# A change to a kernel

A Trainium2 kernel in raw Bass. Each change is traced through the code before it is run; then its result is given, and at the end why.

## The inputs

From the reference program:

~~~python
D_MODEL = 1024
BATCH = 1
SEQ = 1024
DEPTH = 1
CHUNK = 64
N_MEM = 256
EPS = 1e-6
GDN_HEADS = 4
GDN_DK = 128
GDN_DV = 128
CONV_K = 4
DSA_HEADS = 8
DSA_HD = 64
IDX_HEADS = 16
IDX_HD = 64
TOPK_MAX = 256
XA_HEADS = 4
XA_HD = 128
D_FF = ((8 * D_MODEL + 3 * 256 - 1) // (3 * 256)) * 256
GDN_KEY_DIM = GDN_HEADS * GDN_DK
GDN_VAL_DIM = GDN_HEADS * GDN_DV
GDN_CONV_CH = 2 * GDN_KEY_DIM + GDN_VAL_DIM
DSA_DIM = DSA_HEADS * DSA_HD
IDX_Q_DIM = IDX_HEADS * IDX_HD
IN_SPLITS = (GDN_CONV_CH, GDN_VAL_DIM, GDN_HEADS, GDN_HEADS,
             DSA_DIM, DSA_DIM, DSA_DIM, IDX_Q_DIM, IDX_HD, IDX_HEADS)
D_IN = GDN_CONV_CH + GDN_VAL_DIM + 2 * GDN_HEADS + 3 * DSA_DIM + IDX_Q_DIM + IDX_HD + IDX_HEADS
D_MIX = GDN_VAL_DIM + DSA_DIM
XA_DIM = XA_HEADS * XA_HD
kernel_name = "hybrid_gdn_dsa_memxattn_block"
_drawn_inputs = setup_inputs
def setup_inputs(seed: int = 0) -> dict:
    key = jax.random.key(seed)
    ks = jax.random.split(key, 24)
    f32 = jnp.float32
    def dense(k, fan_in, fan_out):
        return jax.random.normal(k, (DEPTH, fan_in, fan_out), f32) * fan_in ** -0.5
    def gain(k, n):
        return 1.0 + 0.02 * jax.random.normal(k, (DEPTH, n), f32)
    x = jax.random.normal(ks[0], (BATCH, SEQ, D_MODEL), f32)
    mem = jax.random.normal(ks[1], (BATCH, N_MEM, D_MODEL), f32)
    dt = jnp.exp(jax.random.uniform(ks[6], (DEPTH, GDN_HEADS), f32, np.log(1e-3), np.log(1e-1)))
    return {
        "x": x,
        "mem": mem,
        "g_mix": gain(ks[2], D_MODEL),
        "w_in": dense(ks[3], D_MODEL, D_IN),
        "conv_w": jax.random.normal(ks[4], (DEPTH, CONV_K, GDN_CONV_CH), f32) * CONV_K ** -0.5,
        "a_log": jnp.log(jax.random.uniform(ks[5], (DEPTH, GDN_HEADS), f32, 1.0, 16.0)),
        "dt_bias": dt + jnp.log(-jnp.expm1(-dt)),
        "g_gdn_out": gain(ks[7], GDN_DV),
        "g_q_dsa": gain(ks[8], DSA_HD),
        "g_k_dsa": gain(ks[9], DSA_HD),
        "w_out": dense(ks[10], D_MIX, D_MODEL),
        "g_xattn": gain(ks[11], D_MODEL),
        "g_mem": gain(ks[12], D_MODEL),
        "w_xq": dense(ks[13], D_MODEL, XA_DIM),
        "w_xkv": dense(ks[14], D_MODEL, 2 * XA_DIM),
        "g_xq": gain(ks[15], XA_HD),
        "g_xk": gain(ks[16], XA_HD),
        "w_xo": dense(ks[17], XA_DIM, D_MODEL),
        "g_ffn": gain(ks[18], D_MODEL),
        "w_gu": dense(ks[19], D_MODEL, 2 * D_FF),
        "w_down": dense(ks[20], D_FF, D_MODEL),
    }
def setup_inputs(seed=0):
    import zlib
    import numpy as np
    out = dict(_drawn_inputs(seed))
    spreads = {}
    factors = {'g_gdn_out': 6.555,
     'g_q_dsa': 8.0,
     'g_k_dsa': 8.0,
     'g_xattn': 8.0,
     'g_mem': 8.0,
     'g_xq': 8.0,
     'g_xk': 8.0,
     'g_ffn': 4.264}
    for name, (base, spread) in spreads.items():
        noise = np.random.default_rng([zlib.crc32(name.encode()), seed]).standard_normal(out[name].shape)
        drawn = base * np.exp(spread * noise) if base else spread * noise
        out[name] = __import__('jax').numpy.asarray(drawn.astype(out[name].dtype))
    for name, factor in factors.items():
        out[name] = (out[name] * factor).astype(out[name].dtype)
    return out
~~~

## The kernel

This version passes the check below. Parts that the changes do not touch are left out, as marked.

~~~python
from contextlib import ExitStack
import concourse.bass as bass
from concourse import mybir
F32 = mybir.dt.float32
F32R = mybir.dt.float32r
I32 = mybir.dt.int32
ALU = mybir.AluOpType
ACT = mybir.ActivationFunctionType
AX = mybir.AxisListType.X
P = 128
SEQ, D, N_MEM = 1024, 1024, 256
CHUNK = 64
KT = D // P
TT = SEQ // P
BANK = 512
HALVES = SEQ // BANK
EPS = 1e-6
GH, GD = 4, 128
SH, SD = 8, 64
IH = 16
TOPK = 256
XH = 4
D_FF = 2816
KB = 1024
BIG = 1e30
TAKEN = -3e38
N_SMALL = 88
C_QKV, C_Z, C_B, C_DQ, C_DK, C_DV, C_IQ, C_IK = 0, 1536, 2048, 2056, 2568, 3080, 3592, 4616
EOFF = [P * t * (t + 1) // 2 for t in range(TT + 1)]
RANKED = [7, 2, 3, 6, 5, 4]
NR = len(RANKED)
BITS = 32
FFG = D_FF // 256
RING = 3
# ... lines 35 to 45 stand in the diff
        ins.then_inc(self.sem, 1)
        return ins
    def wait(self, eng, name, rnd=0):
        eng.wait_ge(self.sem, self.value(name, rnd))
def chunks(n):
    return [(c, min(BANK, n - c)) for c in range(0, n, BANK)]
def build_layer(nc, x, mem, g_mix, w_in, conv_w, a_log, dt_bias, g_gdn_out, g_q_dsa, g_k_dsa, w_out,
                g_xattn, g_mem, w_xq, w_xkv, g_xq, g_xk, w_xo, g_ffn, w_gu, w_down, out):
    ctx = ExitStack()
    with ctx:
        base = (nc.sbuf_base + 63) // 64 * 64
        def at(name, shape, kb, dt=F32):
# ... lines 58 to 65 stand in the diff
        d_dram = nc.dram_tensor("dsa_spill", (12, P, SEQ), F32, kind="Internal").ap()
        cur = [0.0]
        def small(name, cols, dt=F32):
            t = at(name, [P, cols], cur[0], dt)
            cur[0] += (cols * 4 + 31) // 32 * 32 / KB
            return t
        ident = small("ident", P)
        Ublk = small("Ublk", P)
        Mblk = small("Mblk", P)
        Us = small("Us", CHUNK)
        Ms = small("Ms", CHUNK)
        I64 = small("I64", CHUNK)
        Lev = small("Lev", 6 * CHUNK)
        negdist = small("negdist", SEQ)
        gB = small("gB", D)
        half_ones = small("half_ones", 2 * P)
        onesw = small("onesw", 63)
# ... lines 83 to 90 left out
        count = small("count", 8)
# ... lines 92 to 114 left out
        assert cur[0] <= 20, cur[0]
# ... lines 116 to 120 left out
        X = at("X", [P, TT, D], 120)
# ... lines 122 to 134 left out
        kdec, vb, wTt = (blk[:, :, 2 * i * BANK:2 * (i + 1) * BANK] for i in range(3))
# ... lines 136 to 140 left out
        Am = at("Am", [P, BANK], 106)
        gam = at("gam", [P, 2, BANK], 108)
        dM = at("dM", [P, BANK], 112)
        gU = at("gU", [P, BANK], 114)
        S = at("S", [P, 2, BANK], 116)
# ... lines 146 to 199 left out
        assert PER % RING == 0
        ups, pairs, freed = {}, {}, []
        for n in range(N_FF):
            if N_OUT <= n < N_KV or n >= N_XO:
                pairs.setdefault(n - (n - N_OUT) % 2 if n < N_KV else n - (n - N_XO) % 2, len(pairs))
                freed.append(("pair" if n not in pairs else "first", len(pairs)))
# ... lines 206 to 238 left out
        class Norm:
            def __init__(self, tag, X, n, dst, ready, flip=0, last=None):
                self.X, self.n, self.dst, self.ready, self.flip = X, n, dst, ready, flip
                self.last = n if last is None else last
                self.ss, self.sd, self.rs, self.xn, self.tr, self.hi, self.lo = (
                    sem(f"{tag}_{x}") for x in ("ss", "sd", "rs", "xn", "tr", "hi", "lo"))
            def bank(self, t, j):
                return 2 * ((t + self.flip) % 2) + j + (4 if t >= self.last else 0)
        def dst_of(m, part, t, j):
            return m.dst[:, part, 4 * j:4 * j + 4, t * P:(t + 1) * P]
        def blocks(bank):
            return ps[:, bank, :].rearrange("p (k c) -> p k c", c=P)
        def norm_act(act, m, after=None):
            def evac(t):
                for j in range(2):
                    act.wait_ge(m.tr, 2 * t + j + 1)
                    act.activation(dst_of(m, 0, t, j), blocks(m.bank(t, j)), ACT.Copy).then_inc(m.hi, 1)
            for t in range(m.n):
# ... lines 257 to 259 left out
                act.activation(junk[:, t % 2, :], m.X[:, t, :], ACT.Square,
                               accum_out=ss[:, t:t + 1]).then_inc(m.ss, 1)
                act.wait_ge(m.ss, t + 1)
                act.activation(sd[:, t:t + 1], ss[:, t:t + 1], ACT.Sqrt, bias=eps_t[:, 0:1],
# ... lines 264 to 269 left out
        def norm_dve_lo(dve, m, t):
            for j in range(2):
                dve.wait_ge(m.hi, 2 * t + j + 1)
                dve.tensor_tensor(dst_of(m, 1, t, j), blocks(m.bank(t, j)),
                                  dst_of(m, 0, t, j).bitcast(F32), ALU.subtract).then_inc(m.lo, 1)
        def norm_pool_tile(pool, m, t, g_count):
# ... lines 276 to 280 left out
            link("p", pool, p_chain, pool.tensor_tensor(xn[:, t % 2, :], m.X[:, t, :], gB[:, :], ALU.mult))
            pool.wait_ge(m.rs, t + 1)
            pool.wait_ge(m.xn, t)
            pool.tensor_tensor(xn[:, t % 2, :], xn[:, t % 2, :], bc(rs[:, t:t + 1], [P, D]), ALU.mult).then_inc(m.xn, 1)
        def norm_dve_tile(dve, m, t, g_count):
            dve.wait_ge(m.sd, t + 1)
            dve.reciprocal(rs[:, t:t + 1], sd[:, t:t + 1]).then_inc(m.rs, 1)
            if m.last == m.n or t not in POOL_TILES:
# ... lines 289 to 295 left out
                dve.scalar_tensor_tensor(xn[:, t % 2, :], m.X[:, t, :], rs[:, t:t + 1], gB[:, :],
# ... lines 297 to 303 left out
        def norm_pe_tile(pe, m, t):
# ... lines 305 to 307 left out
            for j in range(2):
                for k in range(4):
                    mm = pe.transpose(ps[:, m.bank(t, j), k * P:(k + 1) * P],
# ... lines 311 to 315 left out
        def up_pe(pe, n, src, spans, ncol=P, between=None, second=None):
# ... lines 317 to 320 left out
            for half, (c, w) in enumerate(spans):
# ... lines 322 to 324 left out
                for k in range(KT):
                    hi, lo = (WS[:, n % RING, s, k * ncol:(k + 1) * ncol] for s in (0, 1))
                    pe.matmul(acc, lo, src[:, 0, k, c:c + w], start=(k == 0), stop=False)
                    pe.matmul(acc, hi, src[:, 1, k, c:c + w], start=False, stop=False)
                    mm = pe.matmul(acc, hi, src[:, 0, k, c:c + w], start=False, stop=(k == KT - 1))
# ... lines 330 to 334 left out
        def down_pe(pe, slots, split, blk, lhs, ready, after=None, third=None):
# ... lines 336 to 359 left out
        def down_dve(dve, blk, first=False, after=None):
            for o in range(16):
                t, h = o // 2, o % 2
                dve.wait_ge(down_out, blk + o + 1)
                if first:
# ... lines 365 to 367 left out
                xs = X[:, t, h * BANK:(h + 1) * BANK]
# ... lines 369 to 386 left out
            if slot < 12:
                return range(2 * slot, 2 * slot + 2)
            return range(24 + 40 * (slot - 12) // Z_SLOTS, 24 + 40 * (slot - 11) // Z_SLOTS)
        cols_ev = sem("cols_tr")
        cols_sb = sem("cols_sb")
        norm1 = Norm("n1", X, TT, HS, lambda e, t: e.wait_ge(x_in[t // 2], 16))
        nm_ss, nm_sd, nm_rs, nm_xn, nm_tr, nm_ev = (sem("nm_" + x) for x in ("ss", "sd", "rs", "xn", "tr", "ev"))
        kw_in = [sem("kw_in0"), sem("kw_in1")]
        kv_done, kv_ev = sem("kv_done"), sem("kv_evac")
        gM_in, kv_out, kv_in = sem("gM_in"), sem("kv_stored"), sem("kv_in")
        m_in = sem("mem_in")
        norm2 = Norm("n2", X, TT, HS, lambda e, t: e.wait_ge(down_add, 16 * 3 + 2 * t + 2),
                     last=TT - 2)
        norm3 = Norm("n3", X, TT, HS, lambda e, t: e.wait_ge(down_add, 16 * 5 + 2 * t + 2), last=TT - 2)
        LV = range(1, 6)
        g0p = steps("g0_pe", ["sums"] + [f"st{u}" for u in range(8)] + ["cols"])
# ... lines 403 to 415 stand in the diff
        tp = steps("gpost_pe", [f"tr{i}" for i in range(TT)])
        T_ON = 6
        td = steps("gpost_dve", ["e0", "r0"] + [f"on0{h}" for h in range(2)] + [f"y{i}" for i in range(T_ON)]
                   + ["e1", "r1"] + [f"on1{h}" for h in range(2)] + [f"y{i}" for i in range(T_ON, TT)])
        ta = steps("gpost_act", [f"q{t}" for t in range(T_ON)] + ["sd0"] + [f"q{t}" for t in range(T_ON, TT)] + ["sd1"])
        z_in = sem("z_in")
        qk_in = [sem(f"qk_in{i}") for i in range(3)]
        D_UNITS = [4, 5, 6, 7, 0, 1, 2, 3]
        d0p = steps("d0_pe", [f"st{u}" for u in D_UNITS] + [f"bc{e}" for e in range(16)])
        d0a = steps("d0_act", [f"sq{u}" for u in D_UNITS] + ["sd"])
        d0d = steps("d0_dve", ["rs"] + [f"n{e}" for e in range(16)])
        v_tr, v_ev = sem("v_tr"), sem("v_ev")
        lg, Lw, ex, rcp, nrm = (sem("dsa_" + x) for x in ("lg", "L", "exp", "r", "norm"))
        ptr, pta, ptd, pvd, dyb = (sem("dsa_" + x) for x in ("ptr", "pt_act", "pt_dve", "pv", "y"))
        duos = [(t, a) for q in range(TT // 2) for a in range(SH // 2) for t in (q, TT - 1 - q)]
        pt0 = [0]
        for t, a in duos:
            pt0.append(pt0[-1] + 2 * len(chunks((t + 1) * P)))
        def pt_banks(i):
            t = duos[i][0]
            per = chunks((t + 1) * P)
            return [(pt0[i] + hp * len(per) + k, hp, c, w) for hp in range(2) for k, (c, w) in enumerate(per)]
# ... lines 438 to 447 left out
            return 6 if j < 7 else 2
        hs_hi, hs_lo = sem("hs_hi"), sem("hs_lo")
        YS = [(10, None), (11, 12), (13, 14), (0, 1), (2, 3), (4, 5), (6, 7), (8, 9)]
        def y_part(k, part):
            i = YS[k][part]
            return y0lo[:, :] if i is None else HS[:, i // KT, i % KT, :]
        xkp = steps("xk_pe", ["stat", "v0", "v1", "bc0", "bc1"])
        xka = steps("xk_act", ["sq", "sd", "v0", "v1"])
        xkd = steps("xk_dve", ["rs", "n0", "n1"])
        xu_done, xu_ev, xsq, xst, xsd, xrs = (sem("xq_" + x) for x in ("half", "evac", "sq", "sums", "sd", "rs"))
        xlg, x_max, xmx, xex, xr, xpn, xptr, xpte = (sem("xa_" + x) for x in (
            "lg", "rawmax", "max", "exp", "r", "pn", "ptr", "pt"))
        xov = sem("xa_ov")
        xo_, xohi, xolo = sem("xa_o"), sem("xa_ohi"), sem("xa_olo")
        f_sil, f_prod, f_hi, f_lo = sem("ff_silu"), sem("ff_prod"), sem("ff_hi"), sem("ff_lo")
        f_half = sem("ff_half")
# ... lines 464 to 471 stand in the diff
            return u, (kD if u < 4 else qD)[:, u % 4, half * BANK:(half + 1) * BANK], half
        def bc_bank(e):
            return e % 3 if e < 8 else e % 2
        def gdn_order(prep, tail, new_v=None, from_state=None, to_state=None, out=None, beside=None):
            def run(step, c):
                if step:
# ... lines 478 to 484 stand in the diff
                run(new_v, c)
                if c < 12:
                    b, parts = c // 4 + 1, PREP[4 * (c % 4):4 * (c % 4) + 4]
                    prep(b, parts[0])
                    run(to_state, c)
                    prep(b, parts[1])
                    run(from_state, c)
                    prep(b, parts[2])
                    run(out, c)
                    prep(b, parts[3])
                else:
                    tail(2 * (c - 12))
                    run(to_state, c)
                    run(from_state, c)
                    run(out, c)
                    tail(2 * (c - 12) + 1)
        block = ctx.enter_context(nc.Block())
        @block.sync
        def _(sp):
# ... lines 504 to 523 left out
            for i in range(4):
                sp.dma_start(X[:, 2 * i:2 * i + 2, :], xv[:, 2 * i:2 * i + 2, :]).then_inc(x_in[i], 16)
# ... lines 526 to 544 left out
            xka.wait(sp, "v1")
# ... lines 546 to 554 left out
            gp.wait(sp, "k1", 3)
            sp.dma_start(kD[:, :, :], back[1]).then_inc(qk_in[1], 16)
            gp.wait(sp, "v1", 3)
            sp.dma_start(zS[:, :, :], z_dram.rearrange("u p c -> p u c")).then_inc(z_in, 16)
            gp.wait(sp, "w1", 3)
# ... lines 560 to 564 left out
            for i in (2, 3):
                sp.dma_start(X[:, 2 * i:2 * i + 2, :], xv[:, 2 * i:2 * i + 2, :]).then_inc(x_in[i], 16)
            sp.wait_ge(pvd, len(duos))
            for i in (0, 1):
                sp.dma_start(X[:, 2 * i:2 * i + 2, :], xv[:, 2 * i:2 * i + 2, :]).then_inc(x_in[i], 16)
# ... lines 570 to 588 left out
            for t in range(TT):
                sp.wait_ge(down_add, 16 * (PAIRS_FF + FFG - 1) + 2 * t + 2)
                sp.dma_start(out[0, t * P:(t + 1) * P, :], X[:, t, :]).then_inc(out_sem, 16)
            sp.wait_ge(out_sem, 16 * TT)
        @block.gpsimd
        def _(pool):
# ... lines 595 to 611 left out
            def split(n_split, slot, land, free, cols):
# ... lines 613 to 616 left out
                pool.tensor_tensor(hi, w, bc(zero1[:, 0:1], [P, cols]), ALU.add).then_inc(w_hi, 1)
                pool.wait_ge(w_hi, n_split + 1)
                pool.tensor_tensor(lo, w, hi.bitcast(F32), ALU.subtract).then_inc(w_split, 1)
            def split_of(n):
                free = None
                if n >= RING:
                    kind, count = freed[n - RING]
                    free = {"up": (unit_done, count), "first": (first_done, count), "pair": (down_out, 16 * count)}[kind]
# ... lines 625 to 636 left out
            for r in (0, CHUNK):
                rows = slice(r, r + CHUNK)
                for dst, src in ((Us, Ublk), (Ms, Mblk), (I64, ident)):
                    pool.tensor_copy(dst[rows, :], src[rows, r:r + CHUNK])
# ... lines 641 to 653 left out
                return ap.rearrange("p (u c) -> p u c", c=CHUNK)
            def mask_of(m):
                return bc(m.unsqueeze(1), [P, 8, CHUNK])
            def gates(b):
                if b:
                    gp.wait(pool, "diff", b - 1)
                else:
                    g0d.wait(pool, "bk2")
                    pool.wait_ge(hs_done, 1)
                for dst, by, name in ((gU, gdec, "gU"), (dM, bk2, "dM")):
                    gl.mark(pool.tensor_tensor(v8(dst[:, :]), bc(by[:, 8 * b:8 * b + 8].unsqueeze(2), [P, 8, CHUNK]),
                                               mask_of(Us[:, :]), ALU.mult), name, b)
            def level(b, s):
                gl.mark(pool.tensor_tensor(v8(gam[:, s % 2, :]), v8(Am[:, :]),
                                           mask_of(Lev[:, s * CHUNK:(s + 1) * CHUNK]), ALU.mult), f"X{s}", b)
            def prep(b, part):
# ... lines 670 to 682 stand in the diff
                elif part in ("z1", "z2", "z3"):
                    gp.wait(pool, f"y{part[1]}", b)
                    level(b, int(part[1]) + 2)
                    if b == 0 and part == "z3":
                        split_of(N_OUT + 1)
                elif part == "z5" and b < 3:
                    gates(b + 1)
                elif part == "next" and b < 3:
                    if b < 0:
                        gates(0)
                    ga.wait(pool, "gam", b + 1)
                    gl.wait(pool, "dM", b + 1)
                    gl.mark(pool.tensor_tensor(gam[:, 0, :], gam[:, 0, :], dM[:, :], ALU.mult), "gD", b + 1)
            def decayed(c):
                if c + 1 == SEQ // CHUNK:
                    return
# ... lines 699 to 703 left out
                sl_.mark(pool.tensor_tensor(Sl[:, :].rearrange("p (a l c) -> p a l c", a=2, l=2),
                                            S[:, (c + 1) % 2, :].rearrange("p (a l c) -> p a l c", a=2, l=2),
                                            bc(last.unsqueeze(3), [P, 2, 2, P]), ALU.mult), "Sl", c)
# ... lines 707 to 709 left out
            for i, (t, a) in enumerate(duos):
                for hp in range(2):
# ... lines 712 to 714 left out
                    pool.tensor_tensor(p, p, bc(sm8[:, 16 + j % 8:17 + j % 8], [P, (t + 1) * P]), ALU.mult).then_inc(nrm, 1)
# ... lines 716 to 720 left out
            def ff_round(g, first=False):
                for j in range(PER):
# ... lines 723 to 733 left out
                    if first and j == 0:
                        for t in POOL_TILES:
                            norm_pool_tile(pool, norm3, t, 3)
            ff_round(0, first=True)
# ... lines 738 to 746 left out
        def both(src, hl):
            return QKV[:, src + 2 * hl:src + 2 * hl + 2, :].rearrange("p a t -> p (a t)")
# ... lines 749 to 757 left out
        def _(pe):
# ... lines 759 to 791 left out
            for j in range(2):
                for q in range(4):
                    col = 4 * j + q
                    mm = pe.matmul(ps[:, 6 + j, q * P:(q + 1) * P], bc(rs[:, 64 + col:65 + col], [P, P]), ident[:, :],
                                   start=True, stop=True)
                xkp.mark(mm, f"bc{j}")
            xka.wait(pe, "v1")
# ... lines 799 to 830 left out
            for u in range(2, 12):
                up_pe(pe, N_QKV + u, HS, WHOLE)
                if u == 3:
                    pe.wait_ge(consts, 2)
                    g0d.wait(pe, "g")
                    for i, lhs in enumerate((Ublk[:, :], Mblk[:, :], half_ones[:, 0:P], half_ones[:, P:2 * P])):
# ... lines 837 to 863 left out
            def last_two(k, first, ready=None):
                for i in first:
# ... lines 866 to 868 left out
                    for half, (c, w) in enumerate(WHOLE):
# ... lines 870 to 878 left out
                    elif i == 1 and k >= 3:
                        mm.then_inc(hs_done, 1)
            def beside(part):
                if part == "diff":
# ... lines 883 to 886 left out
                elif part == "x0":
# ... lines 888 to 905 left out
            def prep(b, part):
                B = b % 2
                if part == "next" and b < 3:
                    if b >= 0:
                        ga.wait(pe, "y5", b)
                    gl.wait(pe, "gU", b + 1)
                    gp.mark(pe.matmul(ps[:, 0, :], Mblk[:, :], gU[:, :], start=True, stop=True), "diff", b + 1)
                elif part == "gq":
                    if b:
                        ga.wait(pe, "w1", b - 1)
                    def gq(bank, src):
                        def fn(ul, par, r):
                            c0 = (4 * b + ul // 2) * P + par * CHUNK
                            c = slice(c0, c0 + CHUNK)
                            return pe.matmul(ps[r, bank, ul * CHUNK:(ul + 1) * CHUNK], both(4, ul % 2)[:, c],
                                             both(src, ul % 2)[:, c], start=True, stop=True)
                        return fn
                    per_unit(b, gq(2, 4))
# ... lines 924 to 936 stand in the diff
                                              ident[:, :])
                        gp.mark(mm, f"{part}{j}", b)
                elif part[0] in "yz":
                    s = int(part[1])
                    def tri(bank, lhs, rhs):
                        return per_unit(b, lambda ul, par, r: pe.matmul(
# ... lines 943 to 949 stand in the diff
                        ga.wait(pe, f"y{s}", b)
                        if s == 5:
                            gd.wait(pe, "vb0", b)
                        elif s > 1:
                            gd.wait(pe, f"TT{s - 1}", b)
                        else:
                            gl.wait(pe, "TT0", b)
                        if s < 5:
                            mm = tri(2, TTm[:, B, :], Ym[:, :])
                        else:
                            mm = tri(1, Ym[:, :], TTm[:, B, :])
                        gp.mark(mm, f"z{s}", b)
                elif part == "w":
                    gd.wait(pe, "TT5", b)
                    for ul in range(8):
                        for par in range(2):
                            r = slice(CHUNK * par, CHUNK * par + CHUNK)
                            c = slice(ul * CHUNK, (ul + 1) * CHUNK)
                            mm = pe.matmul(ps[:, 2 + par, c], nkbd[r, ul * P:(ul + 1) * P], TTm[r, B, c],
                                           start=True, stop=True)
                            if ul == 7:
                                gp.mark(mm, f"w{par}", b)
            def new_v(c):
                b = c // 4
                B = b % 2
                if c % 4 == 0:
                    gd.wait(pe, "TT5", b)
# ... lines 977 to 982 left out
                for ul, hl, hh, r in pairs_of(c):
                    mm = pe.matmul(ps[r, 4, hl * P:(hl + 1) * P], TTm[r, B, ul * CHUNK:(ul + 1) * CHUNK],
                                   vb[r, B, ul * P:(ul + 1) * P], start=(hl == 0), stop=(c == 0 and hl == 1),
                                   skip_group_check=True)
                if c:
                    if c % 4 == 0:
                        ga.wait(pe, "w1", b)
                    sd_.wait(pe, "S", c - 1)
                    for ul, hl, hh, r in pairs_of(c):
                        w0, h = BANK * hh + ul * CHUNK, 2 * hh + hl
                        mm = pe.matmul(ps[r, 4, hl * P:(hl + 1) * P], wTt[:, B, w0:w0 + CHUNK],
                                       S[:, c % 2, h * P:(h + 1) * P], start=False, stop=(hl == 1), skip_group_check=True)
                sp_.mark(mm, "v", c)
            def from_state(c):
                if c:
                    for ul, hl, hh, r in pairs_of(c):
                        w0, h = c * P + CHUNK * hh, 2 * hh + hl
                        mm = pe.matmul(ps[r, 4, 2 * P + hl * P:2 * P + (hl + 1) * P], both(0, hl)[:, w0:w0 + CHUNK],
# ... lines 1001 to 1003 left out
            def to_state(c):
                B = (c // 4) % 2
                sa_.wait(pe, "vn", c)
                for ul, hl, hh, r in pairs_of(c):
                    mm = pe.matmul(ps[:, 6 + hh, hl * P:(hl + 1) * P], kdec[r, B, ul * P:(ul + 1) * P],
                                   vn[r, hl * P:(hl + 1) * P], start=True, stop=True)
                sp_.mark(mm, "s", c)
            def out(c):
                B = (c // 4) % 2
                if c:
                    sd_.wait(pe, "ot", c - 1)
                for ul, hl, hh, r in pairs_of(c):
                    mm = pe.matmul(ps[r, 5, hl * P:(hl + 1) * P], QKm[r, B, ul * CHUNK:(ul + 1) * CHUNK],
# ... lines 1017 to 1019 left out
            def norm_bc(e):
# ... lines 1021 to 1023 left out
                for hp in range(2):
                    mm = pe.matmul(ps[SD * hp:SD * (hp + 1), bc_bank(e), :], bc(pick(g, 2 * j + hp), [32, SD]),
                                   rsH[32 * g:32 * g + 32, :], start=True, stop=True)
                d0p.mark(mm, f"bc{e}")
# ... lines 1028 to 1078 left out
            def logits(i):
# ... lines 1080 to 1083 left out
                for k, (c, w) in enumerate(per):
# ... lines 1085 to 1222 left out
            def ff_round(g, first=False):
                for j in range(4):
                    slot, b0 = (N_FF + j) % RING, 2 * (j % 2)
                    beside, rest = (norm_between(norm3), norm_rest(norm3)) if first and j == 0 else (None, None)
# ... lines 1227 to 1246 left out
            ff_round(0, first=True)
# ... lines 1248 to 1250 left out
        def _(act):
# ... lines 1252 to 1255 left out
            for t in range(2):
                act.activation(junk[:, t, :], M0[:, t, :], ACT.Square, accum_out=ss[:, 64 + t:65 + t]).then_inc(nm_ss, 1)
                act.wait_ge(nm_ss, t + 1)
                act.activation(sd[:, 64 + t:65 + t], ss[:, 64 + t:65 + t], ACT.Sqrt, bias=eps_t[:, 0:1],
# ... lines 1260 to 1285 left out
            xka.mark(act.activation(sd[:, 64:72], ps[:, 6, 0:8], ACT.Sqrt, bias=eps_t[:, 0:1], scale=1.0 / GD), "sd")
# ... lines 1287 to 1289 left out
            def queries(a):
# ... lines 1291 to 1293 left out
                for half, (c, w) in enumerate(SCORED):
# ... lines 1295 to 1303 left out
            for hh in range(2):
                rows = slice(CHUNK * hh, CHUNK * hh + CHUNK)
                w5 = ps[rows, 5, 64:64 + 16 * 8].rearrange("p (c w) -> p c w", w=8)
                for kind in range(2):
                    w0 = 4 * kind + 2 * hh
                    act.activation(by_head(wb2, 32 * kind)[rows], w5[:, :, w0:w0 + 2], ACT.Copy)
# ... lines 1310 to 1323 left out
            def counts(h, beside):
                k, g = h // 2, h % 2
                act.wait_ge(rank_cand, max(1, h))
                for q in range(3 * g, 3 * g + 3):
# ... lines 1328 to 1331 left out
                    act.activation((beside if m % 2 else gB)[:, 0:n], score[:, EOFF[t]:EOFF[t + 1]], ACT.Sign,
                                   bias=cand[:, q:q + 1].bitcast(F32), scale=-1.0,
                                   accum_out=count[:, q:q + 1]).then_inc(rank_count, 1)
# ... lines 1335 to 1339 left out
            for u in range(12):
# ... lines 1341 to 1346 left out
                if u == 1:
# ... lines 1348 to 1353 left out
                    g0a.mark(act.activation(gtmp[:, 32:64], gtmp[:, 32:64], ACT.Ln, bias=1.0), "ln")
# ... lines 1355 to 1361 left out
            def spill(v):
# ... lines 1363 to 1366 left out
                for half in range(HALVES):
                    src = up_bank(n, half) if v < 14 else ps[:, 4 + 2 * (v - 14) + half, :]
                    ins = act.activation(cacc[:, v % 2, half * BANK:(half + 1) * BANK], src, ACT.Silu if v < 4 else ACT.Copy)
# ... lines 1370 to 1372 left out
            for v in range(14):
# ... lines 1374 to 1390 left out
                if v == 12:
# ... lines 1392 to 1394 left out
                    d0a.mark(act.activation(sdH[:, :], ps[:, 7, :], ACT.Sqrt, bias=eps_t[:, 0:1], scale=1.0 / SD), "sd")
# ... lines 1396 to 1402 left out
            def prep(b, part):
                B = b % 2
                if part == "next" and b < 3:
                    gp.wait(act, "diff", b + 1)
                    ga.mark(act.activation(gam[:, 0, :], ps[:, 0, :], ACT.Exp), "gam", b + 1)
                elif part[0] == "y":
                    gp.wait(act, part, b)
                    ga.mark(act.activation(Ym[:, :], ps[:, 0, :], ACT.Copy), part, b)
                elif part == "w":
                    if b >= 2:
                        sp_.wait(act, "o", 4 * (b - 1) - 1)
                    for j in range(2):
                        gp.wait(act, f"w{j}", b)
                        ga.mark(act.activation(wTt[:, B, j * BANK:(j + 1) * BANK], ps[:, 2 + j, :], ACT.Copy),
# ... lines 1417 to 1461 left out
            def exp_of(i, hp):
# ... lines 1463 to 1466 left out
                act.activation(p, p, ACT.Exp, bias=sm8[:, j % 8:j % 8 + 1], scale=-1.0,
# ... lines 1468 to 1480 left out
            def y_hi(k):
                src = yA[:, k, :] if k < 4 else yB[:, k - 4, :]
                if k == 4:
                    act.wait_ge(dyb, len(duos) // 4)
                act.activation(y_part(k, 0), src, ACT.Copy).then_inc(hs_hi, 1)
# ... lines 1486 to 1508 left out
            for j in range(8):
# ... lines 1510 to 1525 left out
                act.activation(sd[:, 32 + 4 * j:36 + 4 * j], ps[:, 7, 4 * j:4 * j + 4], ACT.Sqrt, bias=eps_t[:, 0:1],
# ... lines 1527 to 1532 left out
                for q in range(4):
                    act.activation(Pb[:, p, q * N_MEM:(q + 1) * N_MEM],
                                   ps[:, 2 + q // 2, (q % 2) * N_MEM:(q % 2 + 1) * N_MEM], ACT.Exp,
                                   scale=rs[:, 32 + 4 * j + q:33 + 4 * j + q], bias=sm8[:, 4 * p + q:4 * p + q + 1],
# ... lines 1537 to 1556 left out
        def _(dve):
# ... lines 1558 to 1575 left out
            def queries_lo(a):
                for half, (c0, w) in enumerate(SCORED):
# ... lines 1578 to 1592 left out
            for j in range(2):
                xkp.wait(dve, f"bc{j}")
                xkd.mark(dve.scalar_tensor_tensor(kv0[:, 0, j * BANK:(j + 1) * BANK], kr[:, 2 * j:2 * j + 2, :].rearrange(
                    "p a c -> p (a c)"), gXKQ, ps[:, 6 + j, :], ALU.mult, ALU.mult), f"n{j}")
            for e, (a, j, t, c, w) in enumerate(entries):
# ... lines 1598 to 1613 left out
            for q, t in enumerate(RANKED):
# ... lines 1615 to 1621 left out
            def rank(h):
                k, c = h // 2, slice(3 * (h % 2), 3 * (h % 2) + 3)
                dve.wait_ge(rank_count, 3 * h + 3)
                if k == 0:
                    rlink(dve.tensor_tensor(kth[:, c], count[:, c], limit[:, c], ALU.is_le))
                    rlink(dve.tensor_scalar(thr[:, c], kth[:, c], 1.0, None, ALU.subtract))
                else:
                    rlink(dve.tensor_tensor(keep[:, c], count[:, c], limit[:, c], ALU.is_le))
# ... lines 1630 to 1634 left out
            def above(t):
                q = RANKED.index(t)
                rlink(dve.tensor_scalar(orderW[:, 0:(t + 1) * P], score[:, EOFF[t]:EOFF[t + 1]], kth[:, q:q + 1], 0.0,
                                        ALU.is_gt, ALU.add, accum_out=count[:, q:q + 1]))
# ... lines 1639 to 1643 left out
            def kth_settled():
                rlink(dve.scalar_tensor_tensor(T_up, count[:, 0:NR], float(TOPK), T_up, ALU.is_ge, ALU.mult))
                rlink(dve.tensor_tensor(T_kth, T_kth, T_up, ALU.add))
            def mask(t, stage):
                n, q = (t + 1) * P, RANKED.index(t)
                s = score[:, EOFF[t]:EOFF[t + 1]]
                V, room, tie, order = kth[:, q:q + 1], count[:, q:q + 1], tieW[:, 0:n], orderW[:, 0:n]
                if stage == "count":
                    above(t)
                    rlink(dve.tensor_scalar(room, room, -1.0, float(TOPK), ALU.mult, ALU.add))
                elif stage == "tie":
                    rlink(dve.tensor_scalar(tie, s, V, None, ALU.is_equal))
                elif stage in range(4):
                    c0, c1 = 2 * P * stage, min(2 * P * (stage + 1), n)
                    rlink(dve.tensor_tensor_scan(order[:, c0:c1], bc(ones1[:, 0:1], [P, c1 - c0]), tie[:, c0:c1],
                                                 order[:, c0 - 1:c0] if stage else 0.0, ALU.mult, ALU.add))
                elif stage == "kept":
                    rlink(dve.scalar_tensor_tensor(tie, order, room, tie, ALU.is_le, ALU.mult))
                elif stage == "out":
                    rlink(dve.scalar_tensor_tensor(tie, s, V, tie, ALU.is_le, ALU.subtract))
                else:
# ... lines 1665 to 1672 stand in the diff
                     34: [(5, 2)], 36: [(5, "kept")], 38: [(5, "out"), (5, "bias")], 40: [(6, "count")],
                     42: [(6, "tie")], 44: [(6, 0)], 46: [(6, 1)], 47: [(6, 2), (6, 3)],
# ... lines 1675 to 1691 stand in the diff
                dve.wait_ge(up_freed, ups[N_QKV + u] + 1)
                if u >= 2:
                    dve.wait_ge(silu_ev, u - 1)
                y, r = cacc[:, u % 2, :], raw[:, u % 2, :]
                clink(dve.tensor_scalar(y, r[:, 0:SEQ], tap(u, 0), None, ALU.mult))
                for k in range(1, 4):
                    ins = dve.scalar_tensor_tensor(y, r[:, k:k + SEQ], tap(u, k), y, ALU.mult, ALU.add)
                    if k < 3:
                        clink(ins)
                ins.then_inc(conv_ev, 1)
                if u == 0:
                    g0d.mark(dve.tensor_tensor(by_head(gtmp), by_head(wb2, 32), bc(dtB[:, :].unsqueeze(1), [P, 16, 2]), ALU.add), "z")
                    g0d.wait(dve, "z")
                    g0d.mark(dve.tensor_scalar(gtmp[:, 64:96], gtmp[:, 0:32], 0.0, None, ALU.max), "max")
                    g0d.wait(dve, "max")
                    g0a.wait(dve, "ln")
                    g0d.mark(dve.tensor_tensor(gtmp[:, 64:96], gtmp[:, 64:96], gtmp[:, 32:64], ALU.add), "sp")
                    g0d.wait(dve, "sp")
                    g0a.wait(dve, "ea")
                    g0d.mark(dve.scalar_tensor_tensor(by_head(gdec), by_head(gtmp, 64), -1.0, bc(alB[:, :].unsqueeze(1), [P, 16, 2]),
# ... lines 1712 to 1731 left out
            for v in range(Z_SLOTS):
                if v == 12:
                    columns()
                for h in half_steps(12 + v):
                    rank(h)
            d0a.wait(dve, "sd")
            d0d.mark(dve.reciprocal(rsH[:, :], sdH[:, :]), "rs")
            def v4(t, c0=0):
                return t[:, c0:c0 + 4 * P].rearrange("p (h c) -> p h c", c=P)
            def v8(ap):
                return ap.rearrange("p (u c) -> p u c", c=CHUNK)
            def prep(b, part):
                B = b % 2
                if part == "gq":
                    if b >= 2:
                        sp_.wait(dve, "o", 4 * (b - 1) - 1)
# ... lines 1748 to 1755 stand in the diff
                        sc = slice(8 * b + 4 * tl, 8 * b + 4 * tl + 4)
# ... lines 1757 to 1763 stand in the diff
                    gd.mark(dve.transpose(Tm[:, :], TTm[:, B, :]), "T0", b)
                elif part == "v":
                    if b == 0:
                        g0a.wait(dve, "bk")
# ... lines 1768 to 1774 stand in the diff
                    gp.wait(dve, f"z{s}", b)
                    if s < 5:
                        gd.wait(dve, f"T{s - 1}", b)
                        gd.mark(dve.tensor_tensor(Tm[:, :], Tm[:, :], ps[:, 2, :], ALU.subtract), f"T{s}", b)
                        gd.wait(dve, f"T{s}", b)
                        gd.mark(dve.transpose(TTm[:, B, :], Tm[:, :]), f"TT{s}", b)
                    else:
                        gd.wait(dve, f"TT{s - 1}", b)
                        gd.mark(dve.tensor_tensor(TTm[:, B, :], TTm[:, B, :], ps[:, 1, :], ALU.subtract), f"TT{s}", b)
            def out(c):
                sp_.wait(dve, "o", c)
                o = QKV[:, 0:4, :].rearrange("p (l a) t -> p l (a t)", l=2)[:, :, c * P:(c + 1) * P]
                v = ps[:, 5, 0:2 * P].rearrange("p (l c) -> p l c", c=P)
                if c:
                    qa_.wait(dve, "qs", c - 1)
                    ins = dve.tensor_tensor(o, o, v, ALU.add)
# ... lines 1791 to 1799 left out
                    sd_.mark(dve.tensor_tensor(new, Sl[:, :].rearrange("p (a c) -> p a c", a=2), kv, ALU.add), "S", c)
                else:
                    sd_.mark(dve.tensor_copy(new, kv), "S", c)
# ... lines 1803 to 1810 left out
            def scale_o(i, t0, t1, hl):
                ro = gtmp[:, 32 + 4 * t0:32 + 4 * t1].rearrange("p (c l) -> p c l", l=2)
                o = both(0, hl)[:, 2 * t0 * P:2 * t1 * P].rearrange("p (c k) -> p c k", k=P)
                td.mark(dve.tensor_tensor(o, o, bc(ro[:, :, hl:hl + 1], [P, 2 * (t1 - t0), P]), ALU.mult), f"on{i}{hl}")
# ... lines 1815 to 1819 left out
            def head_norm(e):
                u, src, half = half_unit(e)
                d0p.wait(dve, f"bc{e}")
                d0d.mark(dve.scalar_tensor_tensor(src, src, gK if u < 4 else cols_t[:, 52 + u:53 + u], ps[:, bc_bank(e), :],
# ... lines 1824 to 1840 left out
                    head_norm(6)
                    head_norm(7)
                elif h in (4, 6):
                    if h == 4:
                        dve.wait_ge(qk_in[0], 16)
                        dve.wait_ge(z_in, 16)
                        dve.wait_ge(v_tr, TT)
                    head_norm(2 * h)
                    y_of_tile(3 * (h - 4) // 2)
                else:
                    head_norm(2 * h - 1)
                    y_of_tile(3 * (h - 5) // 2 + 1)
                    head_norm(2 * h)
                    head_norm(2 * h + 1)
                    y_of_tile(3 * (h - 5) // 2 + 2)
            def prep_and_masks(b, part):
# ... lines 1857 to 1863 stand in the diff
                if p in (34, 46):
                    bias_only(p // 46)
                if p == 63:
                    dve.sem_inc(masks_made, 1)
            gdn_order(prep_and_masks, tail, to_state=to_state, out=out)
            mean_o(1, T_ON, TT)
            inverse_o(1, T_ON, TT)
            for hl in range(2):
                scale_o(1, T_ON, TT, hl)
            for t in range(T_ON, TT):
                y_of_tile(t)
            meet(2, dve)
            def logits_of(i, hp):
                t, a = duos[i]
                j, n, h = 2 * i + hp, (t + 1) * P, 2 * a + hp
                dve.wait_ge(lg, j + 1)
# ... lines 1880 to 1898 left out
            def y_lo(k):
                src = yA[:, k, :] if k < 4 else yB[:, k - 4, :]
                dve.wait_ge(hs_hi, k + 1)
                dve.tensor_tensor(y_part(k, 1), src, y_part(k, 0).bitcast(F32), ALU.subtract).then_inc(hs_lo, 1)
# ... lines 1903 to 1926 left out
            for p in range(4):
                down_dve(dve, 16 * p, first=(p == 0), after=y_lo_beside if p == 0 else norm_beside(norm2, 2) if p == 3 else None)
# ... lines 1929 to 1935 left out
            for j in range(8):
# ... lines 1937 to 1957 left out
                dve.tensor_tensor(pv, pv, bc(inv.unsqueeze(2), [P, 4, N_MEM]), ALU.mult).then_inc(xpn, 1)
# ... lines 1959 to 1997 left out
~~~

## The check

Each version is built for the chip and then run in the instruction-level simulator with its race detector on. The run must end, and the outputs must be finite and agree with the reference within bounds. A version can fail by a data race, a semaphore race, a deadlock, NaN or inf, wrong values, a read of memory that it has not written, or a refusal by the build. The simulator fills memory that was never written with NaN and refuses most reads of bytes that still belong to an earlier tile. The race detector takes semaphore waits and drains, with what follows from them, as order. Queue order serves between TensorE's matmuls and transposes, except in the row-tile case below; on another engine it does not order a compute instruction's write after an earlier compute instruction's read, whatever the distance. It also counts as data races, when nothing orders them, two engines on one PSUM bank and 32-partition quadrant, reads included; two matmuls from different row tiles of one tiling mode into one bank and quadrant; and two Pool instructions in which different Q7 cores both read or both write the same 16 partitions, the cores being counted from each operand's start partition. A wait on an engine's compute instruction covers its earlier compute instructions. Most reads of SBUF or PSUM bytes last written under another tensor's name are refused, padding included.

## Change 1, to the kernel above

~~~diff
--- before.py
+++ after.py
@@ -35,11 +35,13 @@
 WHOLE = [(0, BANK), (BANK, BANK)]
 SCORED = [(TOPK, BANK - TOPK), (BANK, BANK)]
 class Steps:
-    def __init__(self, sem, names):
+    def __init__(self, sem, names, first=None):
         self.sem, self.names, self.n = sem, list(names), 0
         self.at = {x: i + 1 for i, x in enumerate(self.names)}
+        self.first = {x: i + 1 for i, x in enumerate(first or self.names)}
+        assert sorted(self.first) == sorted(self.at)
     def value(self, name, rnd=0):
-        return rnd * len(self.names) + self.at[name]
+        return rnd * len(self.names) + self.at[name] if rnd else self.first[name]
     def mark(self, ins, name, rnd=0):
         self.n += 1
         assert self.n == self.value(name, rnd), (name, rnd, self.n)
@@ -58,8 +60,8 @@
             return nc.alloc_sbuf_tensor_at(name, shape, dt, offset=base + int(kb * KB))
         def sem(name):
             return ctx.enter_context(nc.semaphore(name))
-        def steps(name, names):
-            return Steps(sem(name), names)
+        def steps(name, names, first=None):
+            return Steps(sem(name), names, first)
         ps = ctx.enter_context(nc.psum_tensor("ps", [P, 8, BANK], F32))
         z_dram = nc.dram_tensor("z_spill", (GH, P, SEQ), F32, kind="Internal").ap()
         kv_dram = nc.dram_tensor("kv_spill", (P, 2 * 4 * N_MEM), F32, kind="Internal").ap()
@@ -403,13 +405,16 @@
         g0a = steps("g0_act", ["beta", "abs", "exp", "ln", "ea"] + [f"sq{u}" for u in range(8)]
                     + ["rows", "ed", "erem", "last", "bk"])
         g0d = steps("g0_dve", ["z", "max", "sp", "g", "ek", "rk2", "eq", "bk2", "ned", "ked"])
-        gp = steps("gdn_pe", ["diff", "GQ"] + [f"{x}{s}" for s in (1, 2, 3) for x in "yz"]
+        gp = steps("gdn_pe", ["diff", "GQ", "k0", "k1", "v0", "v1"] + [f"{x}{s}" for s in LV for x in "yz"] + ["w0", "w1"],
+                   first=["diff", "GQ"] + [f"{x}{s}" for s in (1, 2, 3) for x in "yz"]
                    + ["k0", "k1", "y4", "z4", "v0", "v1", "y5", "z5", "w0", "w1"])
-        gd = steps("gdn_dve", ["A", "Q", "T0"] + [f"{x}{s}" for s in (1, 2, 3) for x in ("T", "TT")]
+        gd = steps("gdn_dve", ["A", "Q", "nk0", "kd0", "nk1", "kd1", "T0", "vb0", "vb1"]
+                   + [f"{x}{s}" for s in (1, 2, 3, 4) for x in ("T", "TT")] + ["TT5"],
+                   first=["A", "Q", "T0"] + [f"{x}{s}" for s in (1, 2, 3) for x in ("T", "TT")]
                    + ["nk0", "kd0", "nk1", "kd1", "T4", "TT4", "vb0", "vb1", "TT5"])
         hs_done = sem("x_slices_done")
         ga = steps("gdn_act", ["gam"] + [f"y{s}" for s in LV] + ["w0", "w1"])
-        gl = steps("gdn_pool", ["gU", "dM", "gD", "X0", "TT0", "X1"] + [f"X{s}" for s in LV if s > 1])
+        gl = steps("gdn_pool", ["gU", "dM", "gD", "X1", "X0", "TT0"] + [f"X{s}" for s in LV if s > 1])
         sp_, sd_ = steps("scan_pe", ["v", "s", "o"]), steps("scan_dve", ["S", "ot"])
         sa_, sl_ = steps("scan_act", ["vn"]), steps("scan_pool", ["Sl"])
         qs_, qa_ = steps("scan_qs_pe", ["qs"]), steps("scan_qs_act", ["qs"])
@@ -464,8 +469,11 @@
         out_sem = sem("out_stored")
         def bc(ap, shape):
             return ap.to_broadcast(shape)
-        PREP = (["gq", "x0"] + [f"{x}{s}" for s in (1, 2, 3) for x in "yz"]
-                + ["k", "y4", "z4", "v", "y5", "z5", "w", "next"])
+        FIRST = (["gq", "x0"] + [f"{x}{s}" for s in (1, 2, 3) for x in "yz"]
+                 + ["k", "y4", "z4", "v", "y5", "z5", "w", "next"])
+        PREP = ["gq", "k", "x0", "v"] + [f"{x}{s}" for s in LV for x in "yz"] + ["w", "next"]
+        def tok_bank(b, part, j):
+            return (0 if b and part == "k" else 3) if j else 1
         LAST2 = (N_Z + 14, N_Z + 15)
         def half_unit(e):
             u, half = e // 2, e % 2
@@ -478,7 +486,7 @@
                     step(c)
             run(beside, "diff")
             prep(-1, "next")
-            for part in PREP:
+            for part in FIRST:
                 run(beside, part)
                 prep(0, part)
             for c in range(SEQ // CHUNK):
@@ -670,13 +678,13 @@
                 B = b % 2
                 if part == "gq":
                     gd.wait(pool, "A", b)
+                    level(b, 1)
                     if b == 0:
                         pool.wait_ge(hs_done, 4)
                     gl.mark(pool.tensor_tensor(v8(Xm[:, :]), v8(Am[:, :]), mask_of(Lev[:, 0:CHUNK]), ALU.mult), "X0", b)
                 elif part == "x0":
                     gl.wait(pool, "X0", b)
                     gl.mark(pool.tensor_tensor(v8(TTm[:, B, :]), mask_of(I64[:, :]), v8(Xm[:, :]), ALU.subtract), "TT0", b)
-                    level(b, 1)
                 elif part == "y1":
                     gd.wait(pool, "Q", b)
                     level(b, 2)
@@ -924,13 +932,16 @@
                     gp.mark(per_unit(b, gq(3, 0)), "GQ", b)
                 elif part in ("k", "v"):
                     for j in range(2):
-                        bank, src = 1 + 2 * j, 4 if part == "k" else 8
-                        if part == "v":
-                            gd.wait(pe, f"kd{j}", b)
-                        elif j:
-                            gd.wait(pe, "Q", b)
-                        elif b:
-                            gd.wait(pe, "TT5", b - 1)
+                        bank, src = tok_bank(b, part, j), 4 if part == "k" else 8
+                        if b == 0:
+                            gd.wait(pe, f"kd{j}" if part == "v" else "Q", b)
+                        elif part == "k":
+                            if j:
+                                ga.wait(pe, "gam", b)
+                            else:
+                                gd.wait(pe, "TT5", b - 1)
+                        else:
+                            gd.wait(pe, "Q" if j else "kd0", b)
                         for q in range(4):
                             c, hl = 4 * b + 2 * j + q // 2, q % 2
                             mm = pe.transpose(ps[:, bank, q * P:(q + 1) * P], both(src, hl)[:, c * P:(c + 1) * P],
@@ -943,7 +954,7 @@
                             ps[r, bank, ul * CHUNK:(ul + 1) * CHUNK], lhs[r, ul * CHUNK:(ul + 1) * CHUNK],
                             rhs[r, ul * CHUNK:(ul + 1) * CHUNK], start=True, stop=True))
                     if part[0] == "y":
-                        gl.wait(pe, f"X{s}", b)
+                        gl.wait(pe, "TT0" if s == 1 else f"X{s}", b)
                         gd.wait(pe, f"T{s - 1}", b)
                         gp.mark(tri(0, gam[:, s % 2, :], Tm[:, :]), f"y{s}", b)
                     else:
@@ -1665,8 +1676,8 @@
                     rlink(dve.scalar_tensor_tensor(s, tie, -BIG, negdist[:, (TT - 1 - t) * P:SEQ], ALU.mult, ALU.add))
             def bias_only(t):
                 rlink(dve.tensor_copy(score[:, EOFF[t]:EOFF[t + 1]], negdist[:, (TT - 1 - t) * P:SEQ]))
-            MASKS = {15: [(2, "count"), (2, "tie")], 16: [(2, 0), (2, 1)], 17: [(2, "kept"), (2, "out")],
-                     18: [(2, "bias"), (3, "count")], 19: [(3, "tie"), (3, 0)], 20: [(3, 1)], 21: [(3, "kept")],
+            MASKS = {15: [(2, "count"), (2, "tie")], 16: [(2, 0), (2, 1)], 17: [(2, "kept")], 18: [(2, "out"), (2, "bias")],
+                     19: [(3, "count")], 20: [(3, "tie"), (3, 0)], 21: [(3, 1), (3, "kept")],
                      22: [(3, "out"), (3, "bias")], 23: [(4, "count")], 24: [(4, "tie"), (4, 0)], 25: [(4, 1)],
                      26: [(4, 2), (4, "kept")], 28: [(4, "out"), (4, "bias")],
                      30: [(5, "count"), (5, "tie")], 31: [(5, 0), (5, 1)],
@@ -1675,17 +1686,16 @@
                      50: [(6, "kept"), (6, "out")], 52: [(6, "bias"), (7, "count")], 54: [(7, "tie"), (7, 0)],
                      56: [(7, 1)], 58: [(7, 2)], 60: [(7, 3)], 62: [(7, "kept")], 63: [(7, "out"), (7, "bias")]}
             def threshold(p):
-                if p == 10:
+                if p == 13:
                     dve.wait_ge(unit_done, ups[LAST2[1]] + 1)
                     kth_flushed()
                     above(7)
-                elif p == 11:
+                elif p == 14:
                     for t in (2, 3, 6):
                         above(t)
-                elif p == 13:
+                elif p == 15:
                     above(5)
                     above(4)
-                elif p == 14:
                     kth_settled()
             dve.wait_ge(cols_sb, 1)
             for u in range(12):
@@ -1748,8 +1758,10 @@
                     gp.wait(dve, "GQ", b)
                     gl.wait(dve, "gD", b)
                     if b == 0:
+                        dve.wait_ge(hs_done, 3)
+                    gd.mark(dve.tensor_tensor(Am[:, :], ps[:, 2, :], gam[:, 0, :], ALU.mult), "A", b)
+                    if b == 0:
                         dve.wait_ge(hs_done, 4)
-                    gd.mark(dve.tensor_tensor(Am[:, :], ps[:, 2, :], gam[:, 0, :], ALU.mult), "A", b)
                     gd.mark(dve.tensor_tensor(QKm[:, B, :], ps[:, 3, :], gam[:, 0, :], ALU.mult), "Q", b)
                 elif part == "k":
                     for tl in range(2):
@@ -1757,7 +1769,7 @@
                         gp.wait(dve, f"k{tl}", b)
                         for dst, by, name in ((nkbd[:, tl * BANK:(tl + 1) * BANK], ned, "nk"),
                                               (kdec[:, B, tl * BANK:(tl + 1) * BANK], ked, "kd")):
-                            gd.mark(dve.tensor_tensor(v4(dst), v4(ps[:, 1 + 2 * tl, :]), bc(by[:, sc].unsqueeze(2), [P, 4, P]),
+                            gd.mark(dve.tensor_tensor(v4(dst), v4(ps[:, tok_bank(b, part, tl), :]), bc(by[:, sc].unsqueeze(2), [P, 4, P]),
                                                       ALU.mult), f"{name}{tl}", b)
                 elif part == "x0":
                     gl.wait(dve, "TT0", b)
@@ -1768,7 +1780,7 @@
                     for tl in range(2):
                         sc = slice(8 * b + 4 * tl, 8 * b + 4 * tl + 4)
                         gp.wait(dve, f"v{tl}", b)
-                        gd.mark(dve.tensor_tensor(v4(vb[:, B, tl * BANK:(tl + 1) * BANK]), v4(ps[:, 1 + 2 * tl, :]),
+                        gd.mark(dve.tensor_tensor(v4(vb[:, B, tl * BANK:(tl + 1) * BANK]), v4(ps[:, tok_bank(b, part, tl), :]),
                                                   bc(bk[:, sc].unsqueeze(2), [P, 4, P]), ALU.mult), f"vb{tl}", b)
                 elif part[0] == "z":
                     s = int(part[1])
@@ -1857,7 +1869,7 @@
                 prep(b, part)
                 if b < 0:
                     return
-                p = len(PREP) * b + PREP.index(part)
+                p = len(PREP) * b + (PREP if b else FIRST).index(part)
                 threshold(p)
                 for t, stage in MASKS.get(p, ()):
                     mask(t, stage)
~~~

### Trace

1. The hunks, in the diff's order.
 - `Steps` gains a `first` order, used for round 0 only.
 - `steps` passes it on.
 - `gp` and `gd` get new orders for rounds 1 to 3 and keep the old ones as `first`. `gl` moves X1 ahead of X0 and TT0.
 - `FIRST` is the old `PREP`; the new `PREP` puts k and v early. `tok_bank` picks PSUM bank 0, 1 or 3.
 - `gdn_order` walks `FIRST` for block 0.
 - Pool issues `level(b, 1)` in gq.
 - PE parts k and v get new banks and waits. PE y1 waits TT0.
 - `MASKS` and `threshold` move on DVE.
 - DVE A waits `hs_done` 3, and Q waits 4.
 - DVE reads of k and v use `tok_bank`; the mask index p uses `FIRST` or `PREP`.

2. Do the marks agree with `mark`'s assertion?
 - `gp` in rounds 1 to 3: diff, GQ, k0, k1, v0, v1, ten y/z, w0, w1, which is 18 names. `first` also has 2+6+2+2+2+2+2 = 18.
 - `gd` in rounds 1 to 3: A 1, Q 2, nk0 3, kd0 4, nk1 5, kd1 6, T0 7, vb0 8, vb1 9, T1 10, TT1 11, T2 12, TT2 13, T3 14, TT3 15, T4 16, TT4 17, TT5 18. The DVE parts gq, k, x0, v, z1..z5 mark in that order. `first` has 18 too, with TT4 at 15 and vb0 at 16.
 - `gl`: gU, dM, gD, X1, X0, TT0, X2..X5. Pool's gq marks X1 then X0, and x0 marks TT0.
 The assertions hold, and both part lists have 16 entries.

3. Pool `level(b, 1)` writes `gam[:, 1, :]` earlier. Could y5 of block b-1 still read that half? Pool has passed `gd.wait(pool, "A", b)`. DVE's A waits `gp.wait(dve, "GQ", b)`, and GQ follows y5 on PE, so the read is over. `gam[:, 0, :]`, which Q still reads, is untouched until `level(b, 2)` after `gd.wait(pool, "Q", b)`. PE's y1 waits TT0, position 6, which covers X1 at 4.

4. DVE's A now runs at `hs_done` 3, and in block 0 `level(0, 1)` follows A before Pool's own wait for 4. Is `Am` at 106 KiB, or `gam[:, 1, :]` at 110, still part of a slice being read? The address of `HS` and the slice order of `last_two` are left out. `gam[:, 0, :]`, in the same 4 KiB, is already written before that, by ACT behind `gp` diff. These lines do not decide it for `Am`.

5. Banks for b >= 1.
 - k0 goes to bank 1 after `gd.wait(pe, "TT5", b - 1)`, the last reader there.
 - k1 goes to bank 0 after `ga.wait(pe, "gam", b)`, the reader of diff.
 - v0 goes to bank 1 after kd0; v1 goes to bank 3 after Q.
 - y1 then overwrites bank 0, which nk1 and kd1 read. It waits T0 at 7, beyond kd1 at 6.
 - w overwrites bank 3 after TT5, beyond vb1.
 No bank conflict appears here.

6. `kdec`, `vb` and `nkbd` are written earlier in a block. For b = 2, DVE's gq waits `sp_.wait(dve, "o", 3)`, which covers the PE reads of chunks 0 to 3. `nkbd` was read by w of b-1, and DVE's k waits `k0` of b, issued on PE after that w. These close.

7. Masks: in block 0, index 13 is z5, 14 is w and 15 is next. `threshold(15)` ends in `kth_settled()` and runs before the `(2, "count")` stage at 15. The `unit_done` wait moves later on DVE, from 10 to 13, which adds no wait on PE. Stage order per tile is unchanged.

8. A reordered counter changes what every old wait covers, so the unchanged waits need rereading. PE's z part has `if s == 5: gd.wait(pe, "vb0", b)`, and then `mm = tri(1, Ym[:, :], TTm[:, B, :])`. The operand `TTm[:, B, :]` is written by DVE at z4: `gd.mark(dve.transpose(TTm[:, B, :], Tm[:, :]), f"TT{s}", b)`. Does vb0 still imply TT4?
 - Block 0: vb0 is 16 and TT4 is 15, so it does.
 - Block 1: the wait is for 18 + 8 = 26, while TT4 is 18 + 17 = 35. It does not.

9. Is TT4 ordered before z5 by another route? Block 1, y5 and z5 come at c = 3.
 - PE's y5 waits `gd.wait(pe, f"T{s - 1}", b)`: T4, 18 + 16 = 34, one short of TT4.
 - z5 waits `ga` y5. ACT's part waits only `gp` y5, which comes from PE.
 - Between them PE runs `to_state(3)`, which waits `vn` of chunk 3. The printed producers behind it are `v` of chunk 3 and S of chunk 2.
 - DVE's chunk 2 goes: y3, S(2), z3, y4, out(2), then z4 with T4 and TT4. So S(2) and ot(2) both precede TT4.
 - The next DVE scan step after TT4 is S(3), which needs PE's `to_state(3)` and is not waited on before z5.
 - `gl` X5 is made at z3, before z4.
 The ACT lines making `vn` are left out; its printed inputs lie on the PE side. No printed wait reaches 35.

10. So PE may stream `TTm[:, 1, :]` while DVE's transpose is writing it. The engines are joined only by semaphores, and the wait for 34 is met as soon as T4 completes; TT4 still has to run. ACT's copy of Ym makes the true order likely in time, but time is not order to the detector. The same gap recurs at c = 7 and c = 11, in blocks 2 and 3. The write to bank 1 itself is covered: vb0 is its last reader. Only the read of `TTm` lost its cover.

11. The other z parts: s = 2..4 wait `TT{s-1}` explicitly. s = 1 waits `gl` TT0, the Pool writer of `TTm`. Part w and `new_v` wait TT5. Only s = 5 relied on position for its read of `TTm`.

12. Deadlock looks unlikely: each new wait names a step issued earlier in its producer's order. The forecast is a data race on `TTm` between DVE's TT4 and PE's z5, first in block 1; it is missing order on every schedule, and wrong values would only come from a bad interleaving of it.

Verdict before the run: it fails with a data race (chance of passing: 5 in 100).

### Result

The version failed with a data race.

~~~text
RaceCondition: Single-core race (core 0)
READ(blk_108) without proper synchronization with prior op WRITE(blk_108) which is DVE instruction #578, but this READ is only synchronized with DVE instructions through #577.
Prior Instruction I-11853 : DVE StreamTranspose wait:S[gdn_dve]>=34 out=[dt.float32@blk_108_set+7168:[[8192, 128], [1, 512]]] in=[dt.float32@Tm_110_set:[[512, 128], [1, 512]]]  update:S[gdn_dve]++1
Current Instruction I-4364 :  PE Matmult wait:S[gdn_dve]>=26 out=[dt.float32@ps_set+512:[[4096, 64], [1, 64]]] in=[dt.float32@blk_108_set+7168:[[8192, 64], [1, 64]], dt.float32@Ym_112_set:[[512, 64], [1, 64]]] start_tensor_calc=True stop_tensor_calc=True tile_size=(64, 64) tile_position=(0, 0) 
~~~

## Trying a fix

Steps 8 to 10 found it. PE's z5 waits vb0, 18 + 8 = 26, but reads `TTm[:, 1, :]`, which TT4 writes as DVE instruction #578, raising gdn_dve to 35. That instruction starts at 34, after T4, #577. Blocks 1 to 3 must wait TT4; block 0 keeps vb0, 16, which is beyond TT4, 15.

~~~diff
--- before.py
+++ after.py
@@ -961,5 +961,5 @@
                         ga.wait(pe, f"y{s}", b)
                         if s == 5:
-                            gd.wait(pe, "vb0", b)
+                            gd.wait(pe, "TT4" if b else "vb0", b)
                         elif s > 1:
                             gd.wait(pe, f"TT{s - 1}", b)
~~~

In blocks 1 to 3 the wait for TT4, position 17, covers both the transpose into `TTm` and vb0's read of bank 1 at position 8. Block 0 is unchanged. No cycle arises: DVE's z4 needs PE's z4 and out(c), both issued before z5. Rereading the other printed waits against the new orders shows no second gap. The remaining risk is in left-out lines and in the waits of `sp` on k1 and v1 of block 3, which now come earlier. Chance of passing: 84 in 100.

The patched version passed the check.

The run confirms that waiting `TT4` in blocks 1 to 3 cures the race, and that no second fault or deadlock hid behind it under this check; the patched version was not run on a chip. The patch adds only order that z5's read of `TTm` needs, and keeps every move of the change. The earlier `k1` and `v1` waits of `sp` passed too, though no run tested them alone. The printed lines show no other place to mend.

## Why change 1 failed

A wait on a counting semaphore covers only the marks at or before its position; the new `gd` order for rounds 1 to 3 decides this. The old order, now used only for block 0, put `TT4` just before `vb0`, so one wait covered both.

On a chip the order was missing too: the Trainium skill's big-picture page says engines are independent and unsynced access to one memory is a real hazard. Wrong values there are possible; not run.

The trace in hindsight. The forecast of a data race on `TTm`, first in block 1, was right, and steps 8 to 10 decided it. The message's offset +7168 lies in the half used when `B` is 1.

Step 4 rested on the left-out `HS` address and slice order, and step 9 on the unprinted ACT lines that make `vn`. The message bears out step 9. The patched version keeps the `hs_done` 3 wait, so step 4's doubt closes under this check, as do the bank and mask moves of steps 5 and 7.

To carry over. When the order of marks on a shared counting semaphore changes, recompute every unchanged wait on it: list each operand that the instructions behind the wait touch. Round by round, check (the check's Pool case apart) that its last writer, for an operand they overwrite its last readers too, and for one in PSUM every other engine's last access to the same bank and 32-partition quadrant, reads included, still stands at or below the waited value, or is ordered by another wait, by a drain, or, between TensorE's matmuls and transposes (the row-tile case apart), by queue order.
